# A change to a kernel

A Trainium2 kernel in raw Bass. Each change is traced through the code before it is run; then its result is given, and at the end why.

## The inputs

From the reference program:

~~~python
D_MODEL = 1024
BATCH = 1
SEQ = 512
DEPTH = 2
N_META = 16
EXPAND = 2
D_INNER = EXPAND * D_MODEL
N_A = DEPTH // 2
N_B = DEPTH - N_A
GLA_HEADS = 4
GLA_DK_TOTAL = D_INNER // 2
GLA_HEAD_K = GLA_DK_TOTAL // GLA_HEADS
GLA_HEAD_V = D_INNER // GLA_HEADS
GLA_GATE_RANK = 16
GLA_GATE_NORMALIZER = 16.0
GLA_CHUNK = 16
GLA_IN_COLS = 2 * GLA_DK_TOTAL + D_INNER + GLA_GATE_RANK + D_INNER
FOX_HEADS = 16
FOX_HEAD_DIM = D_INNER // FOX_HEADS
FOX_BLOCK = 128
FOX_IN_COLS = 2 * D_INNER
KV_COLS = 2 * D_INNER + FOX_HEADS
RMS_EPS = 1e-6
NEG_INF = -1e30
kernel_name = "gla_fox_yoco_meta_hybrid"
_drawn_inputs = setup_inputs
def setup_inputs(seed: int = 0) -> dict:
    key = jax.random.key(seed)
    ks = jax.random.split(key, 16)
    f32 = jnp.float32
    nrm = lambda k, shape, scale: jax.random.normal(k, shape, f32) * scale
    return {
        "x": nrm(ks[0], (BATCH, SEQ, D_MODEL), 1.0),
        "meta_tokens": nrm(ks[1], (N_META, D_MODEL), 1.0),
        "norm_g": 1.0 + nrm(ks[2], (DEPTH, D_MODEL), 0.02),
        "gla_w_in": nrm(ks[3], (N_A, D_MODEL, GLA_IN_COLS), D_MODEL ** -0.5),
        "gla_w_gate_up": nrm(ks[4], (N_A, GLA_GATE_RANK, GLA_DK_TOTAL), GLA_GATE_RANK ** -0.5),
        "gla_b_gate": nrm(ks[5], (N_A, GLA_DK_TOTAL), 0.02),
        "gla_head_norm_g": 1.0 + nrm(ks[6], (N_A, GLA_HEAD_V), 0.02),
        "gla_w_out": nrm(ks[7], (N_A, D_INNER, D_MODEL), 0.5 * D_INNER ** -0.5),
        "kv_norm_g": 1.0 + nrm(ks[8], (D_MODEL,), 0.02),
        "fox_w_kv": nrm(ks[9], (D_MODEL, KV_COLS), D_MODEL ** -0.5),
        "fox_b_forget": nrm(ks[10], (FOX_HEADS,), 0.02),
        "fox_w_in": nrm(ks[11], (N_B, D_MODEL, FOX_IN_COLS), D_MODEL ** -0.5),
        "fox_w_out": nrm(ks[12], (N_B, D_INNER, D_MODEL), 0.5 * D_INNER ** -0.5),
        "final_norm_g": 1.0 + nrm(ks[13], (D_MODEL,), 0.02),
    }
def setup_inputs(seed=0):
    import zlib
    import numpy as np
    out = dict(_drawn_inputs(seed))
    spreads = {}
    factors = {'norm_g': 4.274,
     'gla_b_gate': 8.0,
     'gla_head_norm_g': 8.0,
     'kv_norm_g': 8.0,
     'fox_b_forget': 8.0,
     'final_norm_g': 2.746}
    for name, (base, spread) in spreads.items():
        noise = np.random.default_rng([zlib.crc32(name.encode()), seed]).standard_normal(out[name].shape)
        drawn = base * np.exp(spread * noise) if base else spread * noise
        out[name] = __import__('jax').numpy.asarray(drawn.astype(out[name].dtype))
    for name, factor in factors.items():
        out[name] = (out[name] * factor).astype(out[name].dtype)
    return out
~~~

## The kernel

This version passes the check below. Parts that the changes do not touch are left out, as marked.

~~~python
import concourse.bass as bass
from concourse import mybir
from contextlib import ExitStack
F32 = mybir.dt.float32
F32R = mybir.dt.float32r
I32 = mybir.dt.int32
ALU = mybir.AluOpType
ACT = mybir.ActivationFunctionType
AX = mybir.AxisListType
P = 128
D_MODEL = 1024
D_INNER = 2 * D_MODEL
# ... lines 13 to 15 left out
HALF = T // 2
KT = D_MODEL // P
# ... lines 18 to 20 left out
CH = 1024
GLA_HEADS = 4
GLA_DK, GLA_DV = D_INNER // 2 // GLA_HEADS, D_INNER // GLA_HEADS
CT, VT = GLA_DK // P, GLA_DV // P
# ... lines 25 to 29 left out
YT = D_INNER // P
EPS = 1e-6
LO_RING, HI_RING = 6, 4
# ... lines 33 to 62 left out
S0, NS = 2, 15
# ... lines 64 to 68 left out
FIRST_STRIPS = ["Q00", "Q01", "K00", "K01", "V00", "R00", "V01", "R01", "V02", "R02", "V03", "R03"]
GP = [(x, h) for h in range(1, GLA_HEADS) for x in "qkvrws"]
GP_STRIPS = {"q": ("Q", 0, 1), "k": ("K", 0, 1), "v": ("V", 1, 0), "r": ("R", 1, 0), "w": ("V", 3, 2), "s": ("R", 3, 2)}
GP_BANK = {1: 2, 6: 2, 7: 2, 2: 3, 5: 0, 3: 0, 4: 1}
GP_ORDER = []
for _n in range(len(GP)):
    GP_ORDER += [(1, _n)] + ([(3, _n - 1)] if _n else []) + [(p, _n) for p in (2, 6, 5, 7, 4)]
GP_ORDER += [(3, len(GP) - 1)]
GP_AT = {x: i + 1 for i, x in enumerate(GP_ORDER)}
T_AT = {0: 1, 2: 2, 1: 3, 3: 4}
GP_OUT, GP_OUT_W = ("11", "22", "21", "12"), ("22", "21", "11", "12")
def pair(x, h):
    return GP.index((x, h))
# ... lines 82 to 88 stand in the diff
                "V02", "G10", "G11", "R02", "X01", "A00", "V03", "A01", "X02", "R03", "A02", "X03"]
    first = [f"A{h - 1}3", f"X{h}0"]
    gates = [f"G{h + 1}{t}" for t in range(CT)] if h + 1 < GLA_HEADS else []
    return (first + gates + [f"X{h}1", f"A{h}0", f"A{h}1", f"X{h}2", f"A{h}2", f"X{h}3"]
            + ([f"A{h}3"] if h + 1 == GLA_HEADS else []))
def strassen(h):
    return S0 <= h < NS
# ... lines 96 to 131 left out
    elif _job[0] in "XG" or _job in ("K00", "LOWF"):
# ... lines 133 to 149 left out
CHUNKS = (FIRST_STRIPS + [c for n in range(len(GP)) for c in pair_chunks(n)] + [f"W{d}{half}" for d in range(KT) for half in "ab"]
# ... lines 151 to 153 left out
CHUNK = {c: n for n, c in enumerate(CHUNKS)}
def loaded(c):
    return c[0] != "e" and not (c[0] == "s" and c[2] in "456") and not (c[0] == "p" and c[3] == "e")
LOADED = [c for c in CHUNKS if loaded(c)]
AT = {c: n for n, c in enumerate(LOADED)}
LOADS = [sum(loaded(CHUNKS[m]) for m in range(n % LO_RING, n + 1, LO_RING)) for n in range(len(CHUNKS))]
# ... lines 160 to 177 left out
def program(nc, xT, consts, vecs, w_low, w_up, w_all, w_f, out, rows_out):
    with ExitStack() as c:
        def sb(name, shape, dt=F32, on=c):
            return on.enter_context(nc.sbuf_tensor(name, shape, dt))
        def sem(name):
            return c.enter_context(nc.semaphore(name))
# ... lines 184 to 195 left out
        with ExitStack() as one:
            y = sb("y", [P, YT, T], F32, one)
            raw = sb("raw", [P, LO_RING, CH], F32, one)
        y_lo = sb("y_lo", [P, YT, T], F32R)
        w_lo = sb("w_lo", [P, LO_RING, CH], F32R)
        w_hi = sb("w_hi", [P, HI_RING, CH], F32R)
# ... lines 202 to 206 left out
        with ExitStack() as one:
            rstd = sb("rstd", [P, T], F32, one)
        rstd_lo = sb("rstd_lo", [P, T], F32R)
# ... lines 210 to 213 left out
        th = sb("th", [P, 3, KT // 2, HALF], F32R)
# ... lines 215 to 218 left out
        with ExitStack() as one:
# ... lines 220 to 227 left out
            s2 = sb("s2", [P, CT, T], F32, one)
# ... lines 229 to 280 left out
                    s1_hi = sb("s1_hi", [P, CH // 2], F32R, three)
# ... lines 282 to 299 left out
        GP_X = {1: (part_of(xh, 0, 0), part_of(xl, 0, 0)), 2: (part_of(xh, 1, 0), part_of(xl, 1, 0)), 3: (part_of(xh, 1, 1), part_of(xl, 1, 1)),
                5: (th[:, 0], part_of(tl, 0, 0)), 6: (th[:, 1], part_of(tl, 0, 1)), 7: (th[:, 2], part_of(tl, 1, 0)),
                4: (part_of(xh, 0, 1), part_of(tl, 1, 1))}
        def four(ap):
            return ap.rearrange("p (k n) -> p k n", n=P)
# ... lines 305 to 313 stand in the diff
        def pair_to(n):
            x, h = GP[n]
# ... lines 316 to 371 left out
        h_loaded = [sem(f"h_loaded{k}") for k in range(KT)]
        w_loaded = [sem(f"w_loaded{n}") for n in range(LO_RING)]
        ones_loaded = sem("ones_loaded")
        first_loaded, set_hi, half_lo = (sem(n) for n in ("first_loaded", "set_hi", "half_lo"))
        vec_loaded, low_loaded, cst_loaded, up_loaded, f_loaded, stored = (
            sem(n) for n in ("vec_loaded", "low_loaded", "cst_loaded", "up_loaded", "f_loaded", "stored"))
        hi_made, lo_made = sem("hi_made"), sem("lo_made")
        job_done, half_done, sums_done, score_done, rtok_done, prob_done = (
            sem(n) for n in ("job_done", "half_done", "sums_done", "score_done", "rtok_done", "prob_done"))
        xh_made, xl_made, squared, added, rooted, rstd_made, rtok_made = (
            sem(n) for n in ("xh_made", "xl_made", "squared", "added", "rooted", "rstd_made", "rtok_made"))
        low_made, zeroed, stack_zeroed, g_stack_zeroed, glow_copied, glow_summed, glow_hi, glow_lo, up_lo, up_stacked = (
# ... lines 384 to 390 stand in the diff
        masked, ghi_made, glo_made, hsq_made, hacc_made, y_made, yn_made, yhi_made, ylo_made = (
            sem(n) for n in ("masked", "ghi_made", "glo_made", "hsq_made", "hacc_made", "y_made", "yn_made", "yhi_made", "ylo_made"))
        h_made, zh_made, zl_made, x2g_made, x2_normed, x2h_made, x2l_made = (
            sem(n) for n in ("h_made", "zh_made", "zl_made", "x2g_made", "x2_normed", "x2h_made", "x2l_made"))
        t_made, thi_made, tlo_made, sum_made, s1hi_made, s1lo_made, prod_done = (
            sem(n) for n in ("t_made", "thi_made", "tlo_made", "sum_made", "s1hi_made", "s1lo_made", "prod_done"))
        copied, out_made, y_kept, y_back = (sem(n) for n in ("copied", "out_made", "y_kept", "y_back"))
        sq_made, acc_made = sem("sq_made"), sem("acc_made")
        sum_hi, sum_lo = sem("sum_hi"), sem("sum_lo")
        norm_spread, diag_made = sem("norm_spread"), sem("diag_made")
        tail_summed, tail_rooted, tail_root, tail_diag, tail_spread, tail_turned, row_act, row_dve, stored_act = (
            sem(n) for n in ("tail_summed", "tail_rooted", "tail_root", "tail_diag", "tail_spread", "tail_turned", "row_act", "row_dve", "stored_act"))
        f_copied, f_sum, f_logit, f_act, cum_done, cum_made, sums_kept, sub_made, pads = (
            sem(n) for n in ("f_copied", "f_sum", "f_logit", "f_act", "cum_done",
                             "cum_made", "sums_kept", "sub_made", "pads"))
        sub_loaded = [sem(f"sub_loaded{b}") for b in range(NBLK)]
        kf_made, khi_made, klo_made, qhi_made, qlo_made, biased = (
            sem(n) for n in ("kf_made", "khi_made", "klo_made", "qhi_made", "qlo_made", "biased"))
# ... lines 409 to 458 left out
        def wait_chunk_used(eng, n):
            name = CHUNKS[n]
            if name[0] == "p":
                eng.wait_ge(prod_done, GP_AT[({"a": 2, "e": 3, "b": 4}[name[3]], int(name[1:3]))])
            elif name[0] == "u":
                g, part = int(name[1]), int(name[2])
                if part < VH - 1:
                    eng.wait_ge(u_used, (VH - 1) * g + part + 1)
                else:
                    eng.wait_ge(job_done, JOB[f"u{g}"] + 1)
            elif name[0] in "rqe" and strassen(int(name[1:])):
                eng.wait_ge(prod_done, made(int(name[1:]), {"r": 2, "e": 3, "q": 4}[name[0]]))
            elif name[0] == "s":
                eng.wait_ge(prod_done, tail_made(int(name[1]), ("n1", "n", "m1", "m", "5", "6", "3")[int(name[2])]))
            elif name[0] not in "Ww":
                eng.wait_ge(job_done, JOB[name] + 1)
            elif name[2] == "b":
                eng.wait_ge(job_done, JOB[name[0:2]] + 1)
            else:
                eng.wait_ge(half_done, int(name[1]) + 1 if name[0] == "W" else KT + 1 + min(int(name[1]), 3))
# ... lines 479 to 482 left out
        def _(sp):
            def load(n):
                if n >= LO_RING:
                    wait_chunk_used(sp, n - LO_RING)
                sp.dma_start(raw[:, n % LO_RING, :], w_all[AT[CHUNKS[n]]]).then_inc(w_loaded[n % LO_RING], 16)
            for k in range(KT):
                sp.dma_start(hT[:, k, :], xT[:, k, :]).then_inc(h_loaded[k], 16)
                if k == 0:
                    sp.dma_start(raw[:, 0, 0:CH // 2], w_all[0, :, 0:CH // 2]).then_inc(first_loaded, 16)
                if k == 2:
                    sp.dma_start(raw[:, 0, CH // 2:CH], w_all[0, :, CH // 2:CH]).then_inc(w_loaded[0], 16)
            load(1)
            sp.dma_start(ones, consts[:, C_ONES:C_ALL]).then_inc(ones_loaded, 16)
            load(2)
            sp.dma_start(cst[:, 0:C_ONES], consts[:, 0:C_ONES]).then_inc(cst_loaded, 16)
            load(3)
# ... lines 499 to 501 left out
            for r in (R_HI, R_MID):
# ... lines 503 to 522 stand in the diff
                else:
                    sp.wait_ge(g_cum, CT * GLA_HEADS + 1)
# ... lines 525 to 536 left out
            for n in range(4, len(CHUNKS)):
                if n in spread:
                    spread_sums(spread[n])
                if n == CHUNK["W2b"]:
                    sp.wait_ge(prod_done, len(GP_ORDER))
# ... lines 542 to 555 left out
                if n == back:
                    sp.wait_ge(prod_done, made(NS - 1, PRODUCTS[-1]))
# ... lines 558 to 560 left out
                if n == CHUNK[f"r{FOX_HEADS - 1}"] + LO_RING:
                    done(sp, f"r{FOX_HEADS - 1}")
                    sp.wait_ge(zhi_made, YT // 2 + 1)
# ... lines 564 to 570 stand in the diff
                sp.wait_ge(final_made, d // 2 + 1)
# ... lines 572 to 578 left out
        def _(pool):
            nc.gpsimd.memset(y_lo[0:R_ALL, 12:15, :].bitcast(F32), 0.0).then_inc(g_stack_zeroed, 1)
# ... lines 581 to 586 left out
            def first_weight_sums():
# ... lines 588 to 590 left out
                s2, s4 = raw[:, e % LO_RING, 0:CH // 2], raw[:, e % LO_RING, CH // 2:CH]
                for n in (r, q):
                    pool.wait_ge(w_loaded[n % LO_RING], 16 * LOADS[n])
# ... lines 594 to 597 left out
                nc.gpsimd.tensor_tensor(s2, s1_raw[:], w11, ALU.add).then_inc(sum_made, 1)
                pool.wait_ge(sum_made, 3)
                nc.gpsimd.tensor_tensor(s4, s2, w12, ALU.add).then_inc(sum_made, 1)
            def later_weight_sums(h):
                i = h - S0
                r, e = CHUNK[f"r{h}"], CHUNK[f"e{h}"]
                w11, w12 = raw[:, r % LO_RING, 0:CH // 2], raw[:, r % LO_RING, CH // 2:CH]
                s2, s4 = raw[:, e % LO_RING, 0:CH // 2], raw[:, e % LO_RING, CH // 2:CH]
                pool.wait_ge(sum_made, 4 * i + 2)
                wait_chunk_used(pool, e - LO_RING)
                nc.gpsimd.tensor_tensor(s2, s1_raw[:], w11, ALU.add).then_inc(sum_made, 1)
                pool.wait_ge(sum_made, 4 * i + 3)
# ... lines 610 to 628 stand in the diff
                if h + 1 < FOX_HEADS:
                    mask_sums(h + 1)
                if S0 < h + 2 < NS:
                    later_weight_sums(h + 2)
        @block.scalar
        def _(act):
            def split(n):
                if n >= len(CHUNKS):
                    return
                name = CHUNKS[n]
                if name[0] == "s" and name[2] in "456":
                    i = int(name[2]) - 4
                    act.wait_ge(sum_made, tail_sum(int(name[1]), (1, 3, 4)[i]))
                    wait_chunk_used(act, n - HI_RING)
                    nc.scalar.activation(w_hi[:, n % HI_RING, 0:SW], s_raw[:, i], ACT.Copy).then_inc(hi_made, 1)
                    return
                if name[0] == "s" and name[2] == "0":
# ... lines 646 to 652 stand in the diff
                            act.wait_ge(s3_sum, 16 * (int(name[1:3]) + 1))
                elif name[0] == "e":
                    act.wait_ge(sum_made, 4 * (int(name[1:]) - S0 + 1))
                else:
                    act.wait_ge(w_loaded[n % LO_RING], 16 * LOADS[n])
                    if name[0] == "q" and strassen(int(name[1:])):
# ... lines 659 to 664 stand in the diff
            hi_next = [CHUNK[f"W{KT - 1}b"] + AHEAD + 1]
            def split_to(name):
                while hi_next[0] <= CHUNK[name]:
                    split(hi_next[0])
# ... lines 669 to 831 left out
            def y_high(h):
                act.wait_ge(score_done, GLA_HEADS)
# ... lines 834 to 836 left out
            def keep(n, i):
                act.wait_ge(prod_done, GP_AT[((1, 6, 7)[i], n)])
# ... lines 839 to 841 left out
            def s1_high(n):
                if n == len(GP):
                    return
                act.wait_ge(s1_sum, 16 * (n + 1))
                if n:
                    act.wait_ge(prod_done, GP_AT[(5, n - 1)])
                else:
                    done(act, "R03")
# ... lines 850 to 855 stand in the diff
                    nc.scalar.activation(part_of(xh, 0, 1), sums_raw[3], ACT.Copy).then_inc(xh_made, 1)
                else:
                    nc.scalar.activation(th[:, n], sums_raw[n], ACT.Copy).then_inc(xh_made, 1)
            def tokens_high(k, t):
                nc.scalar.activation(part_of(xh, k, t), part_of(hT, k, t), ACT.Copy).then_inc(xh_made, 1)
            for h in range(GLA_HEADS):
                if h == 0:
# ... lines 863 to 885 left out
                    gla_square(0, 0)
# ... lines 887 to 900 stand in the diff
                    gla_square(0, 2)
# ... lines 902 to 908 left out
                    token_sums_high(3)
                    continue
                else:
# ... lines 912 to 967 stand in the diff
                if h + 1 < GLA_HEADS:
                    gate_abs(h + 1, 0)
# ... lines 970 to 976 stand in the diff
                    y_high(0)
# ... lines 978 to 987 stand in the diff
                gla_square(h, 1)
                gla_values_hi(h, 2)
                keep(n, 1)
                s1_high(n + 1)
# ... lines 992 to 998 stand in the diff
            gla_square(3, 3)
            head_sum_hi(3)
            split(CHUNK["W1a"])
            root("h3", GLA_DV)
            ahead("W0a")
            ahead("W0b")
# ... lines 1005 to 1279 left out
        def _(dve):
            def split(n):
                if n >= len(CHUNKS):
                    return
# ... lines 1284 to 1290 stand in the diff
                        wait_chunk_used(dve, n - LO_RING)
                        nc.vector.tensor_tensor(w_lo[:, n % LO_RING, 0:SW], s_raw[:, i - 4], w_hi[:, n % HI_RING, 0:SW].bitcast(F32), ALU.subtract).then_inc(lo_made, 1)
                        return
# ... lines 1294 to 1299 stand in the diff
                split(CHUNK[name] + AHEAD)
            lo_next = [CHUNK["u00"]]
            def split_to(name):
                while lo_next[0] <= CHUNK[name]:
                    split(lo_next[0])
                    lo_next[0] += 1
            def tt(out, a, b, op, made):
                nc.vector.tensor_tensor(out, a, b, op).then_inc(made, 1)
# ... lines 1308 to 1368 left out
            def gate_logs(h):
                dve.wait_ge(g_act, 4 * h + 4)
                dve.wait_ge(g_min, 2 * h + 2)
                tt(s2[:], s2[:], s1[:], ALU.subtract, g_log)
            def gate_sum(h, t):
                dve.wait_ge(g_log, h + 1)
                nc.vector.tensor_tensor_scan(b_[:, t, :], reset, s2[:, t, :], 0.0, ALU.mult, ALU.add).then_inc(g_cum, 1)
# ... lines 1376 to 1513 left out
            def y_low(h):
# ... lines 1515 to 1547 stand in the diff
                if x != "a":
                    split(CHUNK[f"p{n:02d}{x}"])
                    return
                m = CHUNK[f"p{n:02d}a"]
                tt(w_lo[:, m % LO_RING, CH // 2:CH], raw[:, m % LO_RING, CH // 2:CH], w_hi[:, m % HI_RING, CH // 2:CH].bitcast(F32), ALU.subtract, lo_made)
            def pair_out(n, name):
                x, h = GP[n]
                a, b = pair_to(n)
                product, u, i = {"11": (2, u1, 0), "22": (5, u3[:], 2), "21": (4, u3[:], 2), "12": (3, u2, 1)}[name]
                dve.wait_ge(copied, 3 * n + i + 1)
                dve.wait_ge(prod_done, GP_AT[(product, n)])
# ... lines 1559 to 1569 left out
            def tokens_low(k, t, n):
                dve.wait_ge(xh_made, KT + n)
                tt(part_of(xl, k, t), part_of(hT, k, t), part_of(xh, k, t).bitcast(F32), ALU.subtract, xl_made)
            def token_sums_low(c, k, t, hi, n, used):
                dve.wait_ge(xh_made, KT + n)
                if used:
                    dve.wait_ge(xl_made, KT + used)
                dve.wait_ge(xn_made, KT + 4)
                tt(part_of(tl, k, t), sums_raw[c], hi.bitcast(F32), ALU.subtract, xl_made)
# ... lines 1579 to 1582 left out
            def token_sum(c):
                b11, b12, b21, b22 = (part_of(hT, k, t) for k in range(2) for t in range(2))
                if c == 0:
                    dve.wait_ge(xn_made, KT)
                    dve.wait_ge(glow_lo, 1)
                    dve.wait_ge(up_stacked, 16 * 3)
                    tt(sums_raw[0], b11, b12, ALU.subtract, xn_made)
                elif c == 2:
                    tt(sums_raw[2], b22, b12, ALU.subtract, xn_made)
                elif c == 1:
                    dve.wait_ge(xn_made, KT + 2)
                    nc.vector.scalar_tensor_tensor(sums_raw[1], sums_raw[2], -1.0, b11, op0=ALU.mult, op1=ALU.subtract).then_inc(xn_made, 1)
                else:
                    dve.wait_ge(xn_made, KT + 3)
                    tt(sums_raw[3], sums_raw[1], b21, ALU.add, xn_made)
# ... lines 1598 to 1602 left out
            for h in range(GLA_HEADS):
                if h == 0:
# ... lines 1605 to 1649 left out
                    gate_min(1, 0)
# ... lines 1651 to 1681 stand in the diff
                    else:
# ... lines 1683 to 1685 left out
                    pair_low(n, "b")
                    if h == 1:
# ... lines 1688 to 1734 stand in the diff
                    mul_qc(h)
# ... lines 1736 to 1754 stand in the diff
                    gate_min(h + 1, 1)
                pair_out(n, "21")
                pair_out(n, "11")
                if h:
                    half_inverse(h - 1, 0)
                    half_inverse(h - 1, 1)
# ... lines 1761 to 1771 stand in the diff
                if h + 1 == GLA_HEADS:
                    y_low(1)
                else:
                    gate_logs(h + 1)
                    gate_sum(h + 1, 0)
# ... lines 1777 to 1780 left out
                gla_values_lo(h, 2)
# ... lines 1782 to 1787 stand in the diff
                    difs_first(h + 1)
                    difs_second(h + 1)
                pair_out(n, "22")
# ... lines 1791 to 1796 stand in the diff
            head_add(3, 2)
# ... lines 1798 to 1801 left out
            split(CHUNK["W1a"])
# ... lines 1803 to 1878 left out
            def first_sums(h):
                dve.wait_ge(prod_done, made(h, 6))
                dve.wait_ge(copied, 3 * len(GP) + h - S0 + 1)
# ... lines 1882 to 1886 left out
            def second_sums(h):
                dve.wait_ge(prod_done, made(h, 7))
# ... lines 1889 to 1893 left out
                dve.wait_ge(prod_done, made(h, 4))
                dve.wait_ge(out_made, output(h, "m"))
                tt(fkf[:, 0:HS], bank(2, 0, HS), fkf[:, 0:HS], ALU.add, out_made)
            def last_sum_of(h):
                dve.wait_ge(prod_done, made(h, 3))
# ... lines 1899 to 1905 stand in the diff
                parts = end_groups(g)
# ... lines 1907 to 2293 left out
        def _(pe):
# ... lines 2295 to 2466 left out
            def pair_weights(n, product):
                if product == 5:
                    pe.wait_ge(s1lo_made, n + 1)
                    low = gs1(n)[1]
                    return [(gs1_hi[:, k // 2, k % 2 * P:(k % 2 + 1) * P], low[:, k * P:(k + 1) * P]) for k in range(KT // 2)]
# ... lines 2472 to 2478 stand in the diff
                hi, low = four(w_hi[:, m % HI_RING, c]), four(w_lo[:, m % LO_RING, c])
                return [(hi[:, k, :], low[:, k, :]) for k in range(KT // 2)]
            def gp(product, n):
                w = pair_weights(n, product)
                if n == 0:
                    hi, lo = {1: (4, 2), 2: (5, 3), 6: (3, 1), 5: (1, 4), 7: (2, 5), 3: (6, 6), 4: (7, 7)}[product]
                    pe.wait_ge(xh_made, KT + hi)
                    pe.wait_ge(xl_made, KT + lo)
                if product == 1:
                    if n:
                        pe.wait_ge(copied, 3 * n)
                    else:
                        pe.wait_ge(vt_made, 4)
                        pe.wait_ge(strip_made, 8)
# ... lines 2493 to 2728 left out
            def product(o, w, k0, x):
# ... lines 2730 to 2923 left out
        elif name[0] in "Ww":
            half_rows = name[-1] == "b"
            chunks.append(rows(wo1 if name[0] == "W" else wo2, CH * half_rows, KT, n * P, P))
        elif name[0] in "QKVRp":
# ... lines 2928 to 2976 left out
~~~

## The check

Each version is built for the chip and then run in the instruction-level simulator with its race detector on. The run must end, and the outputs must be finite and agree with the reference within bounds. A version can fail by a data race, a semaphore race, a deadlock, NaN or inf, wrong values, a read of memory that it has not written, or a refusal by the build. The simulator fills memory that was never written with NaN and refuses most reads of bytes that still belong to an earlier tile.

## Change 1, to the kernel above

~~~diff
--- before.py
+++ after.py
@@ -82,7 +82,7 @@
 def gp_out_at(n, name):
     return len(GP_OUT) * n + (GP_OUT_W if GP[n][0] == "w" else GP_OUT).index(name) + 1
 def pair_chunks(n):
-    return [f"p{n:02d}{x}" for x in "aeb"]
+    return [f"p{n:02d}{x}" for x in "abe"]
 def gla_jobs(h):
     if h == 0:
         return ["Q00", "Q01", "K00", "G00", "G01", "K01", "V00", "R00", "X00", "V01", "R01",
@@ -305,9 +305,12 @@
         gs1_hi = xl[:, 0:2, HALF:HALF + 2 * P]
         u1, u2 = x_raw[:, 2, HALF:T], x_raw[:, 3, HALF:T]
         def gs1(n):
-            if n % 2 == 0:
+            if n % 3 == 0:
                 return s1_even[:], s1_even_lo[:]
-            return rstd[:, 0:CH // 2], rstd_lo[:, 0:CH // 2]
+            if n % 3 == 1:
+                return rstd[:, 0:CH // 2], rstd_lo[:, 0:CH // 2]
+            row = 11 if GP[n][1] < GLA_HEADS - 1 else 14
+            return y[:, row, 0:CH // 2], y_lo[:, row, 0:CH // 2]
         def pair_raw(n, x):
             c = raw[:, CHUNK[f"p{n:02d}{x}"] % LO_RING, :]
             return c[:, 0:CH // 2], c[:, CH // 2:CH]
@@ -384,7 +387,8 @@
             sem(n) for n in ("low_made", "zeroed", "stack_zeroed", "g_stack_zeroed", "glow_copied", "glow_summed", "glow_hi", "glow_lo", "up_lo", "up_stacked"))
         strip_made, vt_made, silu_made, vhi_made, vlo_made = (
             sem(n) for n in ("strip_made", "vt_made", "silu_made", "vhi_made", "vlo_made"))
-        s1_loaded, s1_sum, s3_sum, s24_made = (sem(n) for n in ("s1_loaded", "s1_sum", "s3_sum", "s24_made"))
+        s1_loaded, s2_loaded, s4_loaded = (sem(n) for n in ("s1_loaded", "s2_loaded", "s4_loaded"))
+        s1_sum, s2_sum, s3_sum, s4_sum = (sem(n) for n in ("s1_sum", "s2_sum", "s3_sum", "s4_sum"))
         xn_made, whole_made = (sem(n) for n in ("xn_made", "whole_made"))
         g_act, g_min, g_log, g_cum, dif_made, exp_made, mul_made = (
             sem(n) for n in ("g_act", "g_min", "g_log", "g_cum", "dif_made", "exp_made", "mul_made"))
@@ -503,20 +507,45 @@
                 sp.dma_start(up_stack[r:r + RANK, :].bitcast(F32), up_h.bitcast(F32)).then_inc(up_stacked, 16)
             sp.wait_ge(up_lo, 1)
             sp.dma_start(up_stack[R_LO:R_LO + RANK, :].bitcast(F32), up_l.bitcast(F32)).then_inc(up_stacked, 16)
-            def load_pair(m):
-                n, x = int(CHUNKS[m][1:3]), CHUNKS[m][3]
-                if x == "a":
-                    load(m)
-                elif x == "b":
-                    if n == 1:
-                        sp.wait_ge(strip_made, 8)
-                        sp.wait_ge(xn_made, KT)
-                    elif n:
-                        sp.wait_ge(prod_done, GP_AT[(5, n - 2)])
-                    if n:
-                        sp.wait_ge(s1_sum, 16 * n)
-                    sp.dma_start(gs1(n)[0], w_all[AT[f"p{n:02d}b"], :, 0:CH // 2]).then_inc(s1_loaded, 16)
-                    load(m)
+            def load_s1(n):
+                if n == 1:
+                    sp.wait_ge(strip_made, 8)
+                    sp.wait_ge(xn_made, KT)
+                elif n == 2:
+                    sp.wait_ge(xl_made, KT + 7)
+                elif n > 2:
+                    sp.wait_ge(prod_done, GP_AT[(5, n - 3)])
+                if n:
+                    sp.wait_ge(s1_sum, 16 * n)
+                sp.dma_start(gs1(n)[0], w_all[AT[f"p{n:02d}b"], :, 0:CH // 2]).then_inc(s1_loaded, 16)
+            def load_s2(n):
+                m = CHUNK[f"p{n:02d}e"]
+                if n < 2:
+                    wait_chunk_used(sp, m - LO_RING)
+                else:
+                    sp.wait_ge(prod_done, GP_AT[(6, n - 2)])
+                if n:
+                    sp.wait_ge(s2_sum, 16 * n)
+                sp.dma_start(pair_raw(n, "e")[0], w_all[AT[f"p{n:02d}a"], :, 0:CH // 2]).then_inc(s2_loaded, 16)
+            def load_s4(n):
+                m = CHUNK[f"p{n:02d}e"]
+                wait_chunk_used(sp, m - LO_RING)
+                if n:
+                    sp.wait_ge(s4_sum, 16 * n)
+                sp.dma_start(pair_raw(n, "e")[1], w_all[AT[f"p{n:02d}a"], :, CH // 2:CH]).then_inc(s4_loaded, 16)
+            def load_pair(n):
+                load(CHUNK[f"p{n:02d}a"])
+                load_s2(n)
+                if n == 0:
+                    load_s1(0)
+                elif n == 1:
+                    load_s1(1)
+                elif n + 1 < len(GP):
+                    load_s1(n + 1)
+                load(CHUNK[f"p{n:02d}b"])
+                load_s4(n)
+                if n == 1:
+                    load_s1(2)
             def spread_sums(h):
                 if h:
                     sp.wait_ge(biased, NBLK * h)
@@ -564,7 +593,8 @@
                     for r in range(2 * QR):
                         sp.dma_start(yr[:, r, :], y_keep[r]).then_inc(y_back, 16)
                 if CHUNKS[n][0] == "p":
-                    load_pair(n)
+                    if CHUNKS[n][3] == "a":
+                        load_pair(int(CHUNKS[n][1:3]))
                 elif loaded(CHUNKS[n]):
                     load(n)
             for d in range(0, KT, 2):
@@ -610,19 +640,36 @@
                 nc.gpsimd.tensor_tensor(s4, s2, w12, ALU.add).then_inc(sum_made, 1)
             def ptt(out, a, b, op, made):
                 nc.gpsimd.tensor_tensor(out, a, b, op).then_inc(made, 1)
-            def pair_sums(n):
+            def first_sum(n):
+                pool.wait_ge(s1_loaded, 16 * (n + 1))
+                pool.dma_start(gs1(n)[0], w_all[AT[f"p{n:02d}b"], :, CH // 2:CH], accum_op=ALU.add).then_inc(s1_sum, 16)
+            def second_sum(n):
+                pool.wait_ge(s2_loaded, 16 * (n + 1))
+                pool.wait_ge(s1_sum, 16 * (n + 1))
+                pool.dma_start(pair_raw(n, "e")[0], gs1(n)[0], accum_op=ALU.add).then_inc(s2_sum, 16)
+            def third_sum(n):
                 b = CHUNK[f"p{n:02d}b"]
-                from_a, from_b = (w_all[AT[f"p{n:02d}{x}"]] for x in "ab")
-                s1_ = gs1(n)[0]
-                s3 = raw[:, b % LO_RING, 0:CH // 2]
-                pool.wait_ge(s1_loaded, 16 * (n + 1))
-                pool.dma_start(s1_, from_b[:, CH // 2:CH], accum_op=ALU.add).then_inc(s1_sum, 16)
                 pool.wait_ge(w_loaded[b % LO_RING], 16 * LOADS[b])
                 if n:
                     pool.wait_ge(s3_sum, 16 * n)
-                pool.dma_start(s3, from_a[:, 0:CH // 2], accum_op=ALU.add).then_inc(s3_sum, 16)
-            for n in range(len(GP)):
-                pair_sums(n)
+                pool.dma_start(pair_raw(n, "b")[0], w_all[AT[f"p{n:02d}a"], :, 0:CH // 2], accum_op=ALU.add).then_inc(s3_sum, 16)
+            def fourth_sum(n):
+                pool.wait_ge(s4_loaded, 16 * (n + 1))
+                pool.wait_ge(s2_sum, 16 * (n + 1))
+                pool.dma_start(pair_raw(n, "e")[1], pair_raw(n, "e")[0], accum_op=ALU.add).then_inc(s4_sum, 16)
+            first_sum(0)
+            second_sum(0)
+            third_sum(0)
+            fourth_sum(0)
+            first_sum(1)
+            for n in range(1, len(GP)):
+                second_sum(n)
+                if n > 1 and n + 1 < len(GP):
+                    first_sum(n + 1)
+                third_sum(n)
+                fourth_sum(n)
+                if n == 1:
+                    first_sum(2)
             mask_sums(0)
             first_weight_sums()
             for h in range(FOX_HEADS):
@@ -646,7 +693,7 @@
                     act.wait_ge(sum_made, tail_sum(int(name[1]), 2))
                 if name[0] == "p":
                     if name[3] == "e":
-                        act.wait_ge(s24_made, 2 * (int(name[1:3]) + 1))
+                        act.wait_ge(s4_sum, 16 * (int(name[1:3]) + 1))
                     else:
                         act.wait_ge(w_loaded[n % LO_RING], 16 * LOADS[n])
                         if name[3] == "b":
@@ -659,6 +706,9 @@
                         act.wait_ge(sum_made, 4 * (int(name[1:]) - S0) + 2)
                 if n >= HI_RING:
                     wait_chunk_used(act, n - HI_RING)
+                if name[0] == "p" and name[3] == "e":
+                    nc.scalar.activation(w_hi[:, n % HI_RING, CH // 2:CH], raw[:, n % LO_RING, CH // 2:CH], ACT.Copy).then_inc(hi_made, 1)
+                    return
                 nc.scalar.activation(w_hi[:, n % HI_RING, :], raw[:, n % LO_RING, :], ACT.Copy).then_inc(hi_made, 1)
             def ahead(name):
                 split(CHUNK[name] + AHEAD)
@@ -850,6 +900,11 @@
                 nc.scalar.activation(gs1_hi, two(gs1(n)[0]), ACT.Copy).then_inc(s1hi_made, 1)
             def pair_high(n, x):
                 split(CHUNK[f"p{n:02d}{x}"] if n < len(GP) else CHUNK["W0a" if x == "a" else "W0b"])
+            def second_high(n):
+                m = CHUNK[f"p{n:02d}e"]
+                act.wait_ge(s2_sum, 16 * (n + 1))
+                wait_chunk_used(act, m - HI_RING)
+                nc.scalar.activation(w_hi[:, m % HI_RING, 0:CH // 2], raw[:, m % LO_RING, 0:CH // 2], ACT.Copy).then_inc(s1hi_made, 1)
             def token_sums_high(n):
                 act.wait_ge(xn_made, KT + T_AT[n])
                 if n == 3:
@@ -887,14 +942,14 @@
                     gla_values_hi(0, 1)
                     gate_log(1)
                     split(CHUNK["p00a"])
+                    token_sums_high(0)
+                    token_sums_high(2)
+                    token_sums_high(1)
                     gla_gate(0, 2)
                     gla_square(0, 1)
                     gla_values_hi(0, 2)
-                    token_sums_high(0)
-                    token_sums_high(2)
-                    token_sums_high(1)
                     gla_value(0, 3)
-                    pair_high(0, "e")
+                    second_high(0)
                     act.wait_ge(xn_made, KT)
                     done(act, "R03")
                     tokens_high(0, 0)
@@ -912,56 +967,63 @@
                     n = pair("q", h)
                     if h > 1:
                         gla_gate(h - 1, 2)
+                    if h > 1:
+                        second_high(n)
                     keep(n, 0)
                     pair_high(n, "b")
                     if h > 1:
                         gla_gate(h - 1, 3)
                     keep(n, 1)
+                    pair_high(n, "e")
                     pair_high(n + 1, "a")
                     gla_square(h - 1, 3)
                     s1_high(n + 1)
                     head_sum_hi(h - 1)
                     keep(n, 2)
                     decay_qd(h)
-                    pair_high(n + 1, "e")
                     decay_kd(h)
                     n = pair("k", h)
+                    second_high(n)
                     keep(n, 0)
                     pair_high(n, "b")
                     decay_32(h)
                     keep(n, 1)
+                    pair_high(n, "e")
                     pair_high(n + 1, "a")
                     s1_high(n + 1)
                     decay_64(h)
                     keep(n, 2)
-                    pair_high(n + 1, "e")
                     n = pair("v", h)
+                    second_high(n)
                     keep(n, 0)
                     pair_high(n, "b")
                     decay_kb(h)
                     decay_qb(h)
                     keep(n, 1)
+                    pair_high(n, "e")
                     pair_high(n + 1, "a")
                     s1_high(n + 1)
                     decays_last(h)
                     keep(n, 2)
-                    pair_high(n + 1, "e")
                     root(f"h{h - 1}", GLA_DV)
                     n = pair("r", h)
+                    second_high(n)
                     keep(n, 0)
                     pair_high(n, "b")
                     keep(n, 1)
+                    pair_high(n, "e")
                     pair_high(n + 1, "a")
                     s1_high(n + 1)
                     gla_values_hi(h, 0)
                     keep(n, 2)
-                    pair_high(n + 1, "e")
                     gla_gate(h, 0)
                 n = pair("w", h)
+                second_high(n)
                 keep(n, 0)
                 gla_scores_hi(h)
                 gla_gate(h, 1)
                 pair_high(n, "b")
+                pair_high(n, "e")
                 pair_high(n + 1, "a")
                 keep(n, 1)
                 s1_high(n + 1)
@@ -970,7 +1032,6 @@
                 keep(n, 2)
                 if h + 1 < GLA_HEADS:
                     gate_abs(h + 1, 1)
-                pair_high(n + 1, "e")
                 if h + 1 < GLA_HEADS:
                     gate_exp(h + 1)
                 else:
@@ -978,10 +1039,12 @@
                 n = pair("s", h)
                 gla_square(h, 0)
                 gla_values_hi(h, 1)
+                second_high(n)
                 keep(n, 0)
                 if h + 1 < GLA_HEADS:
                     gate_log(h + 1)
                 pair_high(n, "b")
+                pair_high(n, "e")
                 pair_high(n + 1, "a")
                 if h + 1 == GLA_HEADS:
                     y_high(1)
@@ -992,7 +1055,7 @@
                 gla_square(h, 2)
                 keep(n, 2)
                 gla_values_hi(h, 3)
-                pair_high(n + 1, "e")
+            split(CHUNK["W0b"])
             gla_gate(3, 2)
             gla_gate(3, 3)
             y_high(2)
@@ -1284,7 +1347,7 @@
                 name = CHUNKS[n]
                 dve.wait_ge(hi_made, n + 1)
                 if name[0] == "p":
-                    dve.wait_ge(*((s3_sum, 16 * (int(name[1:3]) + 1)) if name[3] == "b" else (s24_made, 2 * (int(name[1:3]) + 1))))
+                    dve.wait_ge(*((s3_sum, 16 * (int(name[1:3]) + 1)) if name[3] == "b" else (s4_sum, 16 * (int(name[1:3]) + 1))))
                 if name[0] == "s":
                     p, i = int(name[1]), int(name[2])
                     if i > 3:
@@ -1294,6 +1357,9 @@
                     dve.wait_ge(sum_made, tail_sum(p, (2, 1, 3, 4)[i]))
                 if name[0] == "r" and strassen(int(name[1:])):
                     dve.wait_ge(sum_made, 4 * (int(name[1:]) - S0 + 1))
+                if name[0] == "p" and name[3] == "e":
+                    tt(w_lo[:, n % LO_RING, CH // 2:CH], raw[:, n % LO_RING, CH // 2:CH], w_hi[:, n % HI_RING, CH // 2:CH].bitcast(F32), ALU.subtract, lo_made)
+                    return
                 nc.vector.tensor_tensor(w_lo[:, n % LO_RING, :], raw[:, n % LO_RING, :], w_hi[:, n % HI_RING, :].bitcast(F32),
                                         ALU.subtract).then_inc(lo_made, 1)
             def ahead(name):
@@ -1515,33 +1581,25 @@
                 for i in range(4 * h, 4 * h + 4):
                     dve.wait_ge(yhi_made, i + 1)
                     tt(y_lo[:, i, :], y[:, i, :], y_hi[:, i, :].bitcast(F32), ALU.subtract, ylo_made)
-            def second_sum(n):
-                m = CHUNK[f"p{n:02d}e"]
-                wait_chunk_used(dve, m - LO_RING)
-                dve.wait_ge(w_loaded[(m - 1) % LO_RING], 16 * LOADS[m - 1])
-                dve.wait_ge(s1_sum, 16 * (n + 1))
-                tt(pair_raw(n, "e")[0], gs1(n)[0], pair_raw(n, "a")[0], ALU.add, s24_made)
-            def fourth_sum(n):
-                dve.wait_ge(s24_made, 2 * n + 1)
-                s2, s4 = pair_raw(n, "e")
-                tt(s4, s2, pair_raw(n, "a")[1], ALU.add, s24_made)
             def first_low(n):
                 if n == len(GP):
                     split(CHUNK["W0a"])
                     return
-                second_sum(n)
-                fourth_sum(n)
                 dve.wait_ge(hi_made, CHUNK[f"p{n:02d}a"] + 1)
-                dve.wait_ge(s24_made, 2 * n + 2)
                 m = CHUNK[f"p{n:02d}a"]
                 tt(w_lo[:, m % LO_RING, 0:CH // 2], raw[:, m % LO_RING, 0:CH // 2], w_hi[:, m % HI_RING, 0:CH // 2].bitcast(F32), ALU.subtract, half_lo)
             def s1_low(n):
                 if n == len(GP):
                     return
-                dve.wait_ge(s1hi_made, n + 1)
-                dve.wait_ge(s24_made, 2 * n + 1)
+                dve.wait_ge(s1hi_made, 2 * n + (1 if n else 2))
+                dve.wait_ge(s2_sum, 16 * (n + 1))
                 raw_, low = gs1(n)
                 tt(two(low), two(raw_), gs1_hi.bitcast(F32), ALU.subtract, s1lo_made)
+            def second_low(n):
+                dve.wait_ge(s1hi_made, 2 * n + (2 if n else 1))
+                dve.wait_ge(s4_sum, 16 * (n + 1))
+                m = CHUNK[f"p{n:02d}e"]
+                tt(w_lo[:, m % LO_RING, 0:CH // 2], raw[:, m % LO_RING, 0:CH // 2], w_hi[:, m % HI_RING, 0:CH // 2].bitcast(F32), ALU.subtract, half_lo)
             def pair_low(n, x):
                 if n == len(GP):
                     return
@@ -1651,31 +1709,34 @@
                     norm_tokens(KT - 1)
                     gate_min(1, 1)
                     token_sum(0)
+                    token_sum(2)
+                    token_sum(1)
                     gla_out(0, 0)
                     gla_values_lo(0, 1)
-                    token_sum(2)
+                    token_sum(3)
                     gla_gate(0, 2)
-                    token_sum(1)
+                    token_sums_low(1, 0, 1, th[:, 1], 3, 0)
+                    gate_logs(1)
                     gla_out(0, 1)
                     gla_values_lo(0, 2)
                     head_add(0, 1)
-                    token_sum(3)
-                    gate_logs(1)
-                    token_sums_low(1, 0, 1, th[:, 1], 3, 0)
                     first_low(0)
                     pair_low(0, "a")
+                    gate_sum(1, 0)
+                    gate_sum(1, 1)
                     done(dve, "R03")
                     tokens_low(0, 0, 4)
                     gla_gate(0, 3)
+                    tokens_low(1, 0, 5)
                     gla_out(0, 2)
                     gla_values_lo(0, 3)
-                    tokens_low(1, 0, 5)
                     head_add(0, 2)
                     continue
                 else:
                     n = pair("q", h)
-                    pair_low(n, "e")
-                    s1_low(n)
+                    second_low(n)
+                    if h == 1:
+                        s1_low(n)
                     if h == 1:
                         token_sums_low(0, 0, 0, th[:, 0], 1, 2)
                         token_sums_low(2, 1, 0, th[:, 2], 2, 3)
@@ -1688,47 +1749,48 @@
                         tokens_low(1, 1, 6)
                         token_sums_low(3, 1, 1, part_of(xh, 0, 1), 7, 6)
                     pair_out(n, "11")
+                    pair_low(n, "e")
                     first_low(n + 1)
                     gla_out(h - 1, 3)
                     head_add(h - 1, 3)
                     if h == 1:
-                        gate_sum(h, 0)
-                        gate_sum(h, 1)
                         difs_first(h)
                         difs_second(h)
                     pair_out(n, "22")
                     pair_out(n, "21")
                     head_sum_lo(h - 1)
                     pair_low(n + 1, "a")
-                    pair_low(n + 1, "e")
                     s1_low(n + 1)
                     n = pair("k", h)
+                    second_low(n)
                     pair_out(n - 1, "12")
                     pair_low(n, "b")
                     pair_out(n, "11")
                     difs_third(h)
                     mul_qd(h)
                     mul_q32(h)
+                    pair_low(n, "e")
                     first_low(n + 1)
                     pair_out(n, "22")
                     pair_out(n, "21")
                     pair_low(n + 1, "a")
-                    pair_low(n + 1, "e")
                     s1_low(n + 1)
                     difs_last(h)
                     n = pair("v", h)
+                    second_low(n)
                     pair_out(n - 1, "12")
                     pair_low(n, "b")
                     pair_out(n, "11")
                     mul_q64(h)
+                    pair_low(n, "e")
                     first_low(n + 1)
                     pair_out(n, "22")
                     pair_out(n, "21")
                     pair_low(n + 1, "a")
-                    pair_low(n + 1, "e")
                     s1_low(n + 1)
                     mul_qj(h)
                     n = pair("r", h)
+                    second_low(n)
                     pair_out(n - 1, "12")
                     pair_low(n, "b")
                     pair_out(n, "11")
@@ -1736,19 +1798,21 @@
                     gla_values_lo(h, 0)
                     muls_far(h)
                     muls_k(h)
+                    pair_low(n, "e")
                     first_low(n + 1)
                     pair_out(n, "22")
                     pair_out(n, "21")
                     pair_low(n + 1, "a")
-                    pair_low(n + 1, "e")
                     s1_low(n + 1)
                 n = pair("w", h)
+                second_low(n)
                 gla_mask(h)
                 pair_out(n - 1, "12")
                 gla_scores_lo(h)
                 pair_low(n, "b")
                 if h + 1 < GLA_HEADS:
                     gate_min(h + 1, 0)
+                pair_low(n, "e")
                 first_low(n + 1)
                 pair_out(n, "22")
                 if h + 1 < GLA_HEADS:
@@ -1761,11 +1825,11 @@
                     head_row(h - 1, 0)
                     head_row(h - 1, 1)
                 pair_low(n + 1, "a")
-                pair_low(n + 1, "e")
                 s1_low(n + 1)
                 if h + 1 == GLA_HEADS:
                     y_low(0)
                 n = pair("s", h)
+                second_low(n)
                 gla_out(h, 0)
                 gla_values_lo(h, 1)
                 pair_out(n - 1, "12")
@@ -1782,6 +1846,7 @@
                 head_add(h, 1)
                 pair_out(n, "11")
                 pair_low(n, "b")
+                pair_low(n, "e")
                 first_low(n + 1)
                 if h + 1 < GLA_HEADS:
                     gate_sum(h + 1, 1)
@@ -1791,6 +1856,7 @@
                 pair_out(n, "21")
                 gla_values_lo(h, 3)
                 pair_low(n + 1, "a")
+                s1_low(n + 1)
             split(CHUNK["W0b"])
             pair_out(len(GP) - 1, "12")
             gla_out(3, 2)
@@ -1899,7 +1965,7 @@
                 dve.wait_ge(out_made, output(h, "m"))
                 tt(fsr(h)[:, HS:SEQ], bank(0, 0, HS), first, ALU.add, out_made)
             def sum_lo_first(h):
-                dve.wait_ge(s1hi_made, len(GP) + h - S0 + 1)
+                dve.wait_ge(s1hi_made, 2 * len(GP) + h - S0 + 1)
                 dve.wait_ge(sum_made, 4 * (h - S0) + 3)
                 tt(s1_lo[:], s1_raw[:], s1_hi[:].bitcast(F32), ALU.subtract, s1lo_made)
             def end_values_first_sum(g):
@@ -2472,7 +2538,9 @@
                 x, half = {1: ("a", 0), 2: ("a", 1), 6: ("e", 0), 3: ("e", 1), 7: ("b", 0), 4: ("b", 1)}[product]
                 m = CHUNK[f"p{n:02d}{x}"]
                 if product == 1:
-                    pe.wait_ge(half_lo, n + 2)
+                    pe.wait_ge(half_lo, 2 * n + 2)
+                elif product == 6:
+                    pe.wait_ge(half_lo, 2 * n + 3)
                 else:
                     pe.wait_ge(lo_made, m + 1)
                 c = slice(half * CH // 2, (half + 1) * CH // 2)
~~~

### Trace

1. The diff, hunk by hunk.
- `pair_chunks`: order a, b, e.
- `gs1`: three slots, the third being `y` row 11 or 14.
- Semaphores: `s24_made` goes; `s2_loaded`, `s4_loaded`, `s2_sum`, `s4_sum` come.
- SP: `load_pair` becomes `load_s1`, `load_s2`, `load_s4` and two full loads.
- Pool: four accumulating DMAs per pair.
- ACT: `split` of "e" covers the second half only; `second_high` does the first half on `s1hi_made`; calls move.
- DVE: `second_sum` and `fourth_sum` go; `second_low` comes on `half_lo`; token sums and `gate_sum(1, ·)` move.
- `sum_lo_first` and `pair_weights`: new counts.

2. Slots. `FIRST_STRIPS` has 12 entries, so pair n holds chunks 12+3n (a), 13+3n (b), 14+3n (e). In the ring of six, even pairs use slots 0, 1, 2 and odd pairs 3, 4, 5. p00e is 14 and follows V02; p01e is 17 and follows R03; p02e follows p00e. "e" is still unloaded, so `LOADS` does not count it, and `AT` keeps a before b.

3. Do the chunk counters follow the new order? ACT issues `pair_high` b, e, then a of n+1 in every pair, so `hi_made` matches `n + 1`. DVE issues a, b, e through `pair_low`, so `lo_made` matches `m + 1`, which products 2, 7, 4 and 3 await. At n=17 the next "a" is W0a, and `split(CHUNK["W0b"])` stands after the ACT loop. These agree.

4. `half_lo` held n+2 for `first_low(n)`, so one earlier increment exists. The DVE order is now first_low(0), second_low(0), first_low(1), second_low(1): first_low(n) gives 2n+2 and second_low(n) 2n+3. Products 1 and 6 wait for exactly these.

5. `s1hi_made`: ACT runs `second_high(0)` first, then s1_high(0) (its call is in lines left out). `s1_low(0)` asks 2 and `second_low(0)` asks 1. For n≥1, `s1_high(n)` sits in pair n−1 before `second_high(n)`, giving 2n+1 and 2n+2 as awaited. The total is 36, and `sum_lo_first` adds `2 * len(GP)`.

6. Declarations suggest that `raw`/`w_lo`, `y`/`y_lo` and `rstd`/`rstd_lo` share bytes, the first of each pair being released before the second is made. Can a low write destroy a DMA source? `second_sum(n)` reads `gs1(n)[0]`; `s1_low(n)` waits `s2_sum` 16(n+1). `fourth_sum(n)` reads the first half of e; `second_low(n)` waits `s4_sum` 16(n+1). The Trainium skill's DMA page says that the full increment means the data has landed, so both reads are over. Closed.

7. Can a reload overtake a reader? `load_s2(n)` for n≥2 waits for product 6 of n−2; that product awaited `second_low(n-2)`, hence `s4_sum` and the ACT copy. `load_s4(n)` uses `wait_chunk_used`, product 3 of n−2. `load_s1(n)` for n>2 waits for product 5 of n−3, which awaited `s1_low(n-3)`. The halves are disjoint bytes.

8. Semaphores shared by DMAs: the Trainium skill warns that two in flight on one semaphore can meet a wait early. `load_s1`, `load_s2` and `load_s4` wait for 16n of their sum before issuing load n, and each sum waits for its own load. `third_sum` waits 16n itself. One DMA per semaphore is in flight.

9. Values: s1 = b0+b1; s2 = a0+s1; s3 = b0+a0; s4 = a1+s2. The removed vector adds gave the same s2 and s4. Sources and destinations are F32 `[P, 512]`, and the accumulating DMAs go out on the Pool queue, as the Trainium skill requires. A row of `y` has T columns, 528 from 512 plus 16, so 512 fit.

10. Who else holds `y` rows 11 and 14? Row 11 serves n=2, 5, 8, 11. Before n=2, `load_s1(2)` waits `xl_made` KT+7, the last token sum. By the row numbering in `y_low`, row 11 belongs to head 2's fourth output; `gla_out(2, 3)` comes after `pair_out(12, "11")`, product 2 of 12, later than product 5 of 11. Row 14 serves n=14 and 17; it lies under the low stack of rows 12:15, read by gate jobs, G31 the last. `load_s1(14)` waits product 5 of 11. Product 6 of 11 needs `second_high(11)`, which follows `gate_abs(3, 1)` on ACT, which needs that gate job. `gla_out(3, 2)` follows `pair_out(17, "12")`, the last product. Definitions of `sums_raw` and the stacks are left out, but the printed waits cover the uses seen.

11. `w_hi` ring of four: e of n follows b of n−1 (product 4), b follows a of n−1 (product 2), a follows e of n−2 (product 3). `second_high(n)` waits product 4 of n−1, ahead of product 6 of n. `pair_high(n+1, "a")` waits product 3 of n−1, which follows product 1 of n. Neither needs a later ACT call.

12. Is there a cycle over SP and Pool? In `load_pair(n)` for n≥2, SP waits on products 2, 6, 5, 4, 3 of pairs n−2. Pool's `first_sum(n+1)` stands before `third_sum(n)` and needs only product 5 of n−2. For n=1, `load_s1(2)` waits for token lows that need no pair-2 data, and `first_sum(2)` comes after `fourth_sum(1)`. No cycle.

13. Does `second_low(n)` in pair s, ahead of `gla_out(h, 0)`, block ACT's `gla_square(h, 0)`, which now precedes `second_high(n)`? The old code had ACT reach W0b only after `gla_square(3, 2)`, while DVE split W0b before `gla_out(3, 2)`. The square therefore does not await that output. `second_low(n+1)` before `pair_out(n, "12")` needs products 7 and 4 of n, which precede product 3 of n. Closed.

14. Moved head-0 work: token sums go 0, 2, 1, 3 as `T_AT` says, and `token_sums_low` finds KT+4 because `token_sum(3)` now precedes it. `gate_sum(1, 0)` follows `gate_logs(1)`.

15. Tail: W0a, W0b, W1a and W1b follow p16a, p16b, p16e and p17a; W2b follows p17e, product 3 of 17, matching its existing full wait.

16. No fault is established. The riskiest new access is `second_low` writing over s2 while `fourth_sum` reads it; `dve.wait_ge(s4_sum, 16 * (n + 1))` closes it. What remains is the unseen use of `y` rows and of the token-sum buffers written earlier. The forecast is a pass.

Verdict before the run: it passes the check (chance of passing: 77 in 100).

### Result

The version passed the check.

## Why change 1 passed

A near version failed with a data race:

~~~text
RaceCondition: Single-core race (core 0)
READ(s1_hi) without proper synchronization with prior op WRITE(s1_hi) which is Activation instruction #504, but this READ is only synchronized with Activation instructions through #503.
Prior Instruction I-2266 : ACT Activation wait:S[sum_made]>=1 out=[dt.float32r@s1_hi_set:[[512, 128], [1, 512]]] in=[dt.float32@s1_raw_set:[[512, 128], [1, 512]], 0, 1, 0] func=ActivationFunctionType.Copy  update:S[s1hi_made]++1
[cut]
~~~

From that version to this one:

~~~diff
--- before.py
+++ after.py
@@ -943,10 +943,10 @@
                     gate_log(1)
                     split(CHUNK["p00a"])
+                    token_sums_high(0)
+                    token_sums_high(2)
+                    token_sums_high(1)
                     gla_gate(0, 2)
                     gla_square(0, 1)
                     gla_values_hi(0, 2)
-                    token_sums_high(0)
-                    token_sums_high(2)
-                    token_sums_high(1)
                     gla_value(0, 3)
                     second_high(0)
@@ -1710,23 +1710,25 @@
                     gate_min(1, 1)
                     token_sum(0)
+                    token_sum(2)
+                    token_sum(1)
                     gla_out(0, 0)
                     gla_values_lo(0, 1)
-                    token_sum(2)
+                    token_sum(3)
                     gla_gate(0, 2)
-                    token_sum(1)
+                    token_sums_low(1, 0, 1, th[:, 1], 3, 0)
+                    gate_logs(1)
                     gla_out(0, 1)
                     gla_values_lo(0, 2)
                     head_add(0, 1)
-                    token_sum(3)
-                    gate_logs(1)
-                    token_sums_low(1, 0, 1, th[:, 1], 3, 0)
                     first_low(0)
                     pair_low(0, "a")
+                    gate_sum(1, 0)
+                    gate_sum(1, 1)
                     done(dve, "R03")
                     tokens_low(0, 0, 4)
                     gla_gate(0, 3)
+                    tokens_low(1, 0, 5)
                     gla_out(0, 2)
                     gla_values_lo(0, 3)
-                    tokens_low(1, 0, 5)
                     head_add(0, 2)
                     continue
@@ -1753,6 +1755,4 @@
                     head_add(h - 1, 3)
                     if h == 1:
-                        gate_sum(h, 0)
-                        gate_sum(h, 1)
                         difs_first(h)
                         difs_second(h)
@@ -1966,5 +1966,5 @@
                 tt(fsr(h)[:, HS:SEQ], bank(0, 0, HS), first, ALU.add, out_made)
             def sum_lo_first(h):
-                dve.wait_ge(s1hi_made, len(GP) + h - S0 + 1)
+                dve.wait_ge(s1hi_made, 2 * len(GP) + h - S0 + 1)
                 dve.wait_ge(sum_made, 4 * (h - S0) + 3)
                 tt(s1_lo[:], s1_raw[:], s1_hi[:].bitcast(F32), ALU.subtract, s1lo_made)
~~~

The easiest place to break was far from the pair code. `s1hi_made` is also the count that guards `s1_hi` in the later heads. `GP` has 18 entries (three heads, six letters). Before the change each gave one increment, so head 2 (`S0`) waited for 18 + 0 + 1 = 19. `second_high` now adds one more per pair, so the pairs leave 36 and head 2's write of `s1_hi` makes 37. The changed line `dve.wait_ge(s1hi_made, 2 * len(GP) + h - S0 + 1)` asks 37.

The near version still asked `len(GP) + h - S0 + 1`, 19, a value reached at `s1_high(9)`, long before `s1_hi` is written. Its message shows an Activation write of `s1_hi` from `s1_raw`, waiting `sum_made` >= 1 and incrementing `s1hi_made`, with a read ordered only through instruction #503, not #504. The reader is likely the subtraction in `sum_lo_first`; the message does not print it. `sum_made` cannot cover it, since it counts the sums and not this copy. The rule, from the message: a read must be ordered after the write it depends on. The value needed comes from counting the code.

The pair code keeps its own counts right: `second_low` and `s1_low` ask 1 and 2 for pair 0, then 2n+2 and 2n+1.

On a chip. No chip run of this version is shown, and a pass in the simulator leaves that open.

The trace in hindsight. The forecast was right. Step 5 decided it: 36 increments from the pairs, and `sum_lo_first` moved with them. Step 6 closed the overwrite of live DMA sources.

Step 12 is false in "needs only product 5 of n−2": `load_s1(n + 1)` also waits `s1_sum` at 16(n+1), and it stands on SP behind `load_s2(n)`, which waits for product 6 of n−2 and `s2_sum` at 16n. None of these adds a cycle.

Step 14 is off in "now precedes it": the removed lines show that `token_sum(3)` already stood before `token_sums_low(1, 0, 1, th[:, 1], 3, 0)`. The order it relies on holds in both versions.

Step 10 on the low stack and the gate job, and step 13 on the square not awaiting the output, rested on left-out lines or inference. The pass settles, for the simulator, the `y` rows and the token-sum buffers left open in step 16.

To carry over. When a change adds increments to an existing semaphore, recount every later wait on it, including those in a different phase that start from the old total, such as `len(GP)` here.
